# A change to a kernel

A Trainium2 kernel in raw Bass. Each change is traced through the code before it is run; then its result is given, and at the end why.

## The inputs

From the reference program:

~~~python
D_MODEL = 1024
BATCH = 1
SEQ = 256
DEPTH = 2
N_HEADS = 8
N_KV_HEADS = 2
HEAD_DIM = 64
ATTN_WIDTH = N_HEADS * HEAD_DIM
KV_WIDTH = N_KV_HEADS * HEAD_DIM
WINDOW = 128
ROT_DIM = HEAD_DIM // 4
ROPE_THETA = 500000.0
HGRN_HEADS = 4
HGRN_HEAD_DIM = 128
HGRN_WIDTH = HGRN_HEADS * HGRN_HEAD_DIM
CHUNK = 64
NORM_EPS = 1e-6
MASK_VALUE = -1e30
SPLITS = (ATTN_WIDTH, KV_WIDTH, KV_WIDTH, ATTN_WIDTH,
          HGRN_WIDTH, HGRN_WIDTH, HGRN_WIDTH, HGRN_WIDTH,
          D_MODEL, D_MODEL)
IN_WIDTH = 2 * ATTN_WIDTH + 2 * KV_WIDTH + 4 * HGRN_WIDTH + 2 * D_MODEL
DEPTH_2 = 1
N_ATT_HEADS = 8
ATT_WIDTH = N_ATT_HEADS * HEAD_DIM
Q_BLOCK = 128
CONV_WIDTH = 512
CONV_K = 3
N_GROUPS = 4
EXPERTS_PER_GROUP = 4
N_EXPERTS = N_GROUPS * EXPERTS_PER_GROUP
TOP_K_IN_GROUP = 2
D_EXPERT = 256
PLE_DIM = 256
EPS = 1e-6
NEG_INF = -1e30
PROJ_SIZES = (ATT_WIDTH, ATT_WIDTH, ATT_WIDTH, N_ATT_HEADS,
              CONV_WIDTH, CONV_WIDTH, CONV_WIDTH, D_MODEL, D_MODEL)
def setup_inputs(seed=0):
    out = dict(first_inputs(seed))
    for name, value in second_inputs(seed + 1).items():
        if name != "x":
            out[name + "_2"] = value
    return out
def setup_inputs(seed=0):
    import zlib
    import numpy as np
    out = dict(_drawn_inputs(seed))
    spreads = {}
    factors = {'attn_sinks': 8.0,
     'lb_logits': 6.515,
     'q_norm_g_2': 3.968,
     'k_norm_g_2': 4.785,
     'b_rg_2': 3.176,
     'b_re_2': 21.435,
     'ple_norm_g_2': 6.364}
    for name, (base, spread) in spreads.items():
        noise = np.random.default_rng([zlib.crc32(name.encode()), seed]).standard_normal(out[name].shape)
        drawn = base * np.exp(spread * noise) if base else spread * noise
        out[name] = __import__('jax').numpy.asarray(drawn.astype(out[name].dtype))
    for name, factor in factors.items():
        out[name] = (out[name] * factor).astype(out[name].dtype)
    return out
~~~

## The kernel

This version passes the check below. Parts that the changes do not touch are left out, as marked.

~~~python
from contextlib import ExitStack
import numpy as np
import concourse.bass as bass
from concourse import mybir
F32 = mybir.dt.float32
F32R = mybir.dt.float32r
I32 = mybir.dt.int32
U8 = mybir.dt.uint8
U32 = mybir.dt.uint32
ALU = mybir.AluOpType
ACT = mybir.ActivationFunctionType
AX = mybir.AxisListType.X
P = 128
TT = 2
D = 1024
HEAD = 64
KT = D // P
W = 512
# ... lines 19 to 27 left out
B1_TILES = []
# ... lines 29 to 33 left out
NT1 = len(B1_TILES)
# ... lines 35 to 84 left out
        self.first = first
        n = len(names)
        self.per = [(n + (p == first)) // 2 for p in range(2)]
    def turn(self, name, layer=0):
# ... lines 89 to 115 left out
def build(nc, A, out):
    ctx = ExitStack()
    with ctx:
# ... lines 119 to 122 left out
        raw = sb("raw", [P, RING, 2048])
        w_hi = sb("w_hi", [P, RING, 2048], F32R)
        w_lo = sb("w_lo", [P, RING, 2048], F32R)
        x = sb("x", [P, TT, D])
        xm = sb("xm", [P, TT * D])
        hT_hi = sb("hT_hi", [P, KT, TT * P], F32R)
        hT_lo = sb("hT_lo", [P, KT, TT * P], F32R)
# ... lines 130 to 154 left out
        ident = sb("ident", [P, P])
# ... lines 156 to 164 left out
        gain = sb("gain", [P, KT])
# ... lines 166 to 215 left out
        E = [xm[:, 0:1024], xm[:, 1024:2048]]
# ... lines 217 to 246 left out
        raws = [raw[:, i, :] for i in range(RING)] + [raw3[:, :]]
        his = [w_hi[:, i, :] for i in range(RING)] + [w_hi3[:, :]]
        los = [w_lo[:, i, :] for i in range(RING)] + [w_lo3[:, :]]
# ... lines 250 to 253 left out
        def part(first, *shape):
# ... lines 255 to 257 left out
            out = small[:, first:first + n]
# ... lines 259 to 269 left out
        by_size, minus_at, before = part(582, 4), part(586, 4), part(594, 4)
# ... lines 271 to 280 left out
        aux = [ctx.enter_context(nc.psum_tensor(f"aux{i}", [P, 1024], F32)) for i in range(2)]
# ... lines 282 to 286 left out
        raw_loaded = [sem(f"raw_loaded{i}") for i in range(RING + 1)]
        hi_split, lo_split, tile_done = sem("hi_split"), sem("lo_split"), sem("tile_done")
# ... lines 289 to 295 left out
        hT_hi_ready, hT_lo_ready = sem("hT_hi_ready"), sem("hT_lo_ready")
        names = ("ident_ready", "iota_ready", "amask_ready", "cols_ready", "setup_pe", "lb_in", "lb_exp",
# ... lines 298 to 301 left out
                 "sinkexp_ready", "pT_ready", "z_ready", "g_ready", "gate_ready", "merged", "osq_ready", "oss_ready",
                 "ostd_ready", "b_ready", "bT_hi_ready", "bT_lo_ready", "a_ready", "aT_hi_ready", "aT_lo_ready",
                 "wf_zero", "wf_hi_ready", "wf_lo_ready", "f_bias_in", "f_abs", "f_exp", "cT_ready", "qsq_ready", "qss_ready",
                 "qstd_ready", "q2_ready", "y_ready", "x1_ready",
                 "pT_lo_ready", "x_part", "wr_ready", "logits_T_ready", "logits_ready", "xT_ready", "x_hi_ready", "x_lo_ready", "router_ready", "shift_ready", "exp_ready",
                 "ffn_gain_in", "iota_done", "consts_ready", "ghot_ready", "rank_ready", "total_ready", "order_ready", "pick_ready", "slot_diag_ready",
# ... lines 308 to 314 stand in the diff
        def tile_width(tile):
            return tile[2] * tile[4]
        rows = [("norm_w", A["norm_w"].rearrange("l (k c) -> (l k) c", c=P)),
                ("lb", A["lb_logits"].rearrange("l (k c) -> (l k) c", c=P)),
                ("hgrn", A["hgrn_norm_w"]),
                ("attn_norm", A["attn_norm_g_2"].rearrange("(k c) -> k c", c=P)),
# ... lines 321 to 328 left out
                dst = colrows[a:a + COL_COUNT[name], :]
                if src.shape[1] < P:
                    dst = dst.rearrange("r (two c) -> r two c", two=2)
                    src = src.unsqueeze(1).broadcast_to([1, 2, HEAD])
                engine.dma_start(dst, src).then_inc(loaded, 16)
# ... lines 334 to 339 stand in the diff
        def _(sp):
            def load(t, halves, sofar):
                sp.wait_ge(lo_split, sofar + 1)
                sp.sem_inc(S["load_begun"], 1)
                (dst, src), second = halves
                if t % NT1 in (0, 1):
                    sp.dma_start(dst, src).then_inc(S["half_loaded%d" % (t % NT1)], 16)
                    sp.sem_inc(raw_loaded[slot(t)], 16)
                else:
                    sp.dma_start(dst, src).then_inc(raw_loaded[slot(t)], 16)
                sp.dma_start(*second).then_inc(raw_loaded[slot(t)], 16)
            def halves(t, tile, layer=None):
                matrix, k0, nk, col, width = tile
                w = A[matrix] if layer is None else A[matrix][layer]
                src = w[k0 * P:(k0 + nk) * P, col:col + width].rearrange("(k p) n -> p k n", p=P)
                dst = raws[slot(t)][:, 0:nk * width].rearrange("p (k n) -> p k n", n=width)
                return [(dst[:, 0:nk // 2], src[:, 0:nk // 2]), (dst[:, nk // 2:nk], src[:, nk // 2:nk])]
            def load_late(t, halves_):
                if slot_before(t) in WHOLE_TILES:
                    sp.wait_ge(tile_done, RING + slot_before(t) + 1)
                elif slot_before(t) is not None:
                    sp.wait_ge(lo_split, RING + nth_split(slot_before(t)) + 1)
                else:
                    sp.wait_ge(S["router_ready"], 1)
                for dst, src in halves_:
                    sp.dma_start(dst, src).then_inc(raw_loaded[slot(t)], 16)
            def expert_halves(t, e, part):
                if part == "down":
                    src = A["w_down_2"][e].rearrange("(p k) n -> p (k n)", k=2)
                    return [(raws[slot(t)][:, i * D:(i + 1) * D], src[:, i * D:(i + 1) * D]) for i in range(2)]
                dst = raws[slot(t)].rearrange("p (m n) -> p m n", m=2)
                c = slice(part * D, (part + 1) * D)
# ... lines 372 to 383 stand in the diff
                sp.dma_start(bias[:, a:a + n], src.partition_broadcast(P)).then_inc(in_small, 16)
            sp.dma_start(wf[:], A["w_in_2"][:, 1536:1544].rearrange("(k p) n -> p k n", p=P)).then_inc(in_small, 16)
            sp.dma_start(wr[:, :, 0:4], A["w_rg_2"].rearrange("(k p) n -> p k n", p=P)).then_inc(in_small, 16)
            sp.dma_start(wr[:, :, 4:20], A["w_re_2"].rearrange("(k p) n -> p k n", p=P)).then_inc(in_small, 16)
            for i in range(NT2):
                load(T2 + i, halves(T2 + i, B2_TILES[i]), T2 + i)
                if i == 0:
                    sp.wait_ge(hT_lo_ready, 4 * KT)
                    sp.dma_start(fw, A["final_norm_w"].partition_broadcast(P)).then_inc(in_fw, 16)
                if i == 1:
                    sp.wait_ge(S["b_ready"], 2)
                    sp.dma_start(p_tok, A["p_2"].rearrange("(t p) n -> p t n", p=P)).then_inc(in_p, 16)
# ... lines 396 to 398 left out
            sp.wait_ge(S["order_ready"], 1)
            first = []
            for key in EXPERT_TILES:
                kind, s = key
                t = AT_TILE[key]
                if kind == "up0" and s < 4:
                    first.append(sp.value_load(order_i[0:1, s:s + 1], min_val=0, max_val=3))
                part = {"up0": 0, "up1": 1, "down": "down"}[kind]
                pieces = expert_halves(t, first[s % 4] * 4 + s // 4, part)
                if t == TM + 1:
                    sp.wait_ge(lo_split, RING + slot_before(t) + 1)
                    for half in range(2):
                        for dst, src in pieces:
                            c = slice(half * W, (half + 1) * W)
                            sp.dma_start(dst[:, c], src[:, c]).then_inc(S["first_loaded%d" % half], 16)
                    sp.sem_inc(raw_loaded[slot(t)], 32)
                else:
                    load_late(t, pieces)
            for i, tile in enumerate(group_tiles("w_pg_2", 0, W, KT) + group_tiles("w_pg_2", W, W, KT)):
                load_late(TG + i, halves(TG + i, tile))
            for i, (tt, a, b) in enumerate(OUT_PIECES):
                sp.wait_ge(S["final_ready"], i + 1)
                sp.dma_start(out[tt * P:(tt + 1) * P, a:b], x[:, tt, a:b]).then_inc(S["out_done"], 16)
            sp.wait_ge(S["out_done"], 16 * len(OUT_PIECES))
        @block.gpsimd
        def _(pool):
            angle_count = [0]
            def step(ins):
                angle_count[0] += 1
                ins.then_inc(S["angle_chain"], 1)
                pool.wait_ge(S["angle_chain"], angle_count[0])
            def rope_angles():
# ... lines 431 to 438 left out
                step(pool.tensor_scalar(rope_t[:, 1], rope_t[:, 1], 12582912.0, None, ALU.subtract))
# ... lines 440 to 451 left out
            pool.memset(ident[:], 0.0).then_inc(S["pool_chain"], 1)
# ... lines 453 to 485 left out
            pool.affine_select(out=sel3, in_=sel3, compare_op=ALU.not_equal, fill=-1.0, base=-64,
                               pattern=[[-1, 8], [0, P]], channel_multiplier=1).then_inc(S["selneg_ready"], 1)
            pool.affine_select(out=tri[:, 0:P], in_=tri[:, 0:P], compare_op=ALU.is_ge, fill=0.0, base=0,
                               pattern=[[1, P]], channel_multiplier=-1).then_inc(S["tri_ready"], 1)
# ... lines 490 to 494 left out
            def late_low(tt):
                return pool.tensor_tensor(of_x(x_lo, tt), x[:, tt, W:2 * W].rearrange("p (q k) -> p q k", k=KT),
                                          of_x(x_hi, tt).bitcast(F32), ALU.subtract).then_inc(S["x_lo_ready"], 1)
# ... lines 498 to 503 left out
            pool.tensor_tensor(hT_quarter[:, :, :], hT_hi[:, :, 192:256].bitcast(F32), hT_lo[:, :, 192:256].bitcast(F32), ALU.add
                               ).then_inc(S["quarter_ready"], 1)
        @block.tensor
        def _(pe):
            pe.sem_inc(tile_done, RING)
            for p in range(2):
                pe.sem_inc(mm_free[p], 1)
                pe.sem_inc(aux_free[p], 1)
# ... lines 512 to 519 left out
            def use_tile(t, sofar, body, n, width=2048, first_half=None):
                if first_half is None:
                    pe.wait_ge(lo_split, sofar + (RING + 1))
# ... lines 523 to 528 left out
            def first_products(dst, w, acts, acts_wait, first_half):
                for k in range(2):
                    if first_half == 1 and k == 0:
                        pe.wait_ge(S["first_quarter"], 1)
                    else:
                        pe.wait_ge(S["half_hi"], first_half)
# ... lines 535 to 540 left out
                pe.wait_ge(S["half_lo"], first_half)
                for k in range(2):
                    for c in range(4):
                        pe.matmul(dst[:, c * 256:(c + 1) * 256], w[1][:, k, c * P:(c + 1) * P], acts[0][:, k, :],
                                  start=False, stop=False, skip_group_check=True)
            def group_T(tiles, first, sofar, acts, turn, acts_wait=None, between=None, mid=None, first_half=None):
                pair, value = turn
                pe.wait_ge(mm_free[pair], value)
# ... lines 549 to 558 stand in the diff
                                pe.wait_ge(lo_split, sofar + (RING + 2))
                            if first_half is not None and j == 0 and k < 2:
                                if k == 0:
                                    first_products(mm[pair], parts, acts, acts_wait, first_half)
                                continue
                            if acts_wait is not None:
# ... lines 565 to 570 left out
                    use_tile(first + j, sofar + j, body, W, first_half=first_half)
                    if between is not None:
                        between(j)
            def group(tiles, first, sofar, lhs, turn, lhs_wait=None, between=None, mid=None, in_aux=False, first_half=None, mid_at=2):
# ... lines 575 to 577 left out
                for j, tile in enumerate(tiles):
# ... lines 579 to 581 left out
                    def body(parts):
                        for k in range(nk):
                            if first_half is not None and k == 0:
                                pe.wait_ge(S["half_lo"], first_half + j)
                            if first_half is not None and k == 2:
                                pe.wait_ge(lo_split, sofar + (RING + 1 + j))
                            if mid is not None and j == 0 and k == mid_at:
                                mid()
                            if lhs_wait is not None:
# ... lines 591 to 596 left out
                    use_tile(first + j, sofar + j, body, n, nk * n, first_half)
                    if between is not None:
# ... lines 599 to 605 left out
            def transposes(turn, blocks):
                ps = begin(turn)
                for i, b in enumerate(blocks):
                    last = pe.transpose(ps[:, i * P:(i + 1) * P], b, ident[:])
                end(turn, last)
            def x_transposes(turn, h, halves):
                if halves is not None:
                    pe.wait_ge(x_ready, halves)
                transposes(turn, [x[:, tt, k * P:(k + 1) * P] for k in range(4 * h, 4 * h + 4) for tt in range(TT)])
            def h_transposes(turn, n, halves, c):
                pe.wait_ge(S["merged"], n)
                mine = by_half_of(halves, c)
# ... lines 618 to 624 left out
            hT, aT, bT = (hT_hi, hT_lo), (aT_hi, aT_lo), (bT_hi, bT_lo)
# ... lines 626 to 670 left out
            def keep_busy(times):
                for i in range(times):
                    pe.matmul(aux[0][:, W:W + P], ident[:], ident[:], start=True, stop=True)
            pe.wait_ge(S["ident_ready"], 1)
            keep_busy(4)
            pe.wait_ge(in_norm_w, 16)
            pe.transpose(mm[1][:, 0:2 * KT], colrows[0:2 * KT, :], ident[0:2 * KT, 0:2 * KT]).then_inc(S["setup_pe"], 1)
            keep_busy(2)
            pe.wait_ge(in_x[0], 16)
# ... lines 680 to 686 stand in the diff
            keep_busy(2)
            for L in range(2):
                def job(name):
                    return AUX1.turn(name, L)
                def level(j):
# ... lines 692 to 746 left out
                def col_transposes():
                    if L == 0:
                        pe.wait_ge(in_rows, 16 * 9)
                        pe.transpose(mm[1][:, W:W + N_COLS], colrows, ident[0:N_COLS, 0:N_COLS]).then_inc(S["setup_pe"], 1)
# ... lines 751 to 784 left out
                for i, name in enumerate(("o0", "o1")):
# ... lines 786 to 788 left out
                    if i == 0:
                        pe.sem_inc(aux_ready[AUX1.turn("O0")[0]], 1)
# ... lines 791 to 807 left out
            def scores2(u):
                if u == 0:
# ... lines 810 to 812 left out
                    pe.wait_ge(S["selneg_ready"], 1)
# ... lines 814 to 897 left out
            pe.wait_ge(lo_split, TM + RING + 1)
# ... lines 899 to 939 left out
            def up(s, part):
                t = AT_TILE["up%d" % part, s]
                if t in WHOLE_TILES:
                    pe.wait_ge(raw_loaded[slot(t)], 32 * loads_of(t))
                    if s == 3 and part == 0:
                        pe.wait_ge(S["quarter_ready"], 1)
                elif s > 0:
                    pe.wait_ge(lo_split, nth_split(t) + RING + 1)
# ... lines 948 to 961 left out
                for k in range(4):
                    if s == 0:
                        pe.wait_ge(hT_lo_ready, 6 * KT + 4 * part + k + 1)
                        if k < 3:
                            pe.wait_ge(S["quarter_lo"], 3 * part + k + 1)
                        else:
                            pe.wait_ge(lo_split, t + RING + 1)
# ... lines 969 to 985 left out
            def down(s):
                t = AT_TILE["down", s]
                pe.wait_ge(lo_split, nth_split(t) + RING + 1)
# ... lines 989 to 1062 left out
        def _(act):
            act.sem_inc(hi_split, RING)
# ... lines 1065 to 1068 left out
            def link(ins):
                chain[0] += 1
                ins.then_inc(S["act_chain"], 1)
                act.wait_ge(S["act_chain"], chain[0])
            def release(ins, free, value, event):
                ins.then_inc(free, 1)
                act.wait_ge(free, value + 1)
                act.sem_inc(event, 1)
            def hi(t, width, sofar, loads):
                act.wait_ge(raw_loaded[slot(t)], loads)
                act.wait_ge(tile_done, sofar + 1)
                act.activation(w_hi[:, slot(t), 0:width], raw[:, slot(t), 0:width], ACT.Copy).then_inc(hi_split, 1)
            def hi_in_halves(t, sofar, loads, stage):
                act.wait_ge(S["half_loaded%d" % (t % NT1)], stage * 16 + 16)
                act.wait_ge(tile_done, sofar + 1)
                act.activation(w_hi[:, slot(t), 0:1024], raw[:, slot(t), 0:1024], ACT.Copy).then_inc(S["half_hi"], 1)
                act.wait_ge(raw_loaded[slot(t)], loads)
                act.activation(w_hi[:, slot(t), 1024:2048], raw[:, slot(t), 1024:2048], ACT.Copy).then_inc(hi_split, 1)
            def squares(h, halves):
                if halves is not None:
                    act.wait_ge(x_ready, halves)
# ... lines 1090 to 1093 left out
                if h == 0:
                    link(act.activation(st[:, 4:6], st[:, 0:2], ACT.Identity, bias=one[:, 0:1], scale=1.0 / D))
            def root():
                for tt in range(TT):
                    ins = act.activation(st[:, 6 + tt:7 + tt], st[:, 2 + tt:3 + tt], ACT.Sqrt, bias=st[:, 4 + tt:5 + tt],
                                         scale=1.0 / D)
                ins.then_inc(std_ready, 1)
            def split_T(turn, h, gains, use):
                pair, value = turn
                act.wait_ge(aux_ready[pair], value)
                for k in range(4):
                    act.activation(hT_hi[:, 4 * h + k, :], aux[pair][:, k * 256:(k + 1) * 256], ACT.Copy,
                                   scale=gains[:, 4 * h + k:4 * h + k + 1]).then_inc(hT_hi_ready, 1)
            def split_H(turn, c):
                pair, value = turn
                act.wait_ge(aux_ready[pair], value)
                for j in range(2):
                    k = 4 * c + 2 * j
                    act.activation(hT_hi[:, k:k + 2, :].rearrange("p k t -> p (k t)"), aux[pair][:, j * W:(j + 1) * W], ACT.Copy
                                   ).then_inc(hT_hi_ready, 2)
# ... lines 1114 to 1121 left out
            def copy_out(dst, turn, width, event, func=ACT.Copy, **kw):
                pair, value = turn
                act.wait_ge(aux_ready[pair], value)
                ins = act.activation(dst, aux[pair][:, 0:width], func, **kw)
                release(ins, aux_free[pair], value, event)
            def gains_of(name):
# ... lines 1128 to 1142 stand in the diff
            squares(0, None)
            hi_in_halves(1, 1, 32, 0)
            split_T(AUX1.turn("N1"), 1, gain, 0)
            for L in range(2):
                def per(i):
                    return L * (32 * NT1 // RING) + 32 * (i // RING + 1)
                def layer_hi(i):
                    if i >= NT1:
                        hi_in_halves(i, L * NT1 + i, per(i), L + 1)
                    else:
                        hi(i, tile_width(B1_TILES[i]) if i < NT1 else 2048, L * NT1 + i, per(i))
# ... lines 1154 to 1161 left out
                def sigmoids():
# ... lines 1163 to 1165 left out
                    act.activation(kTh[:], fT, ACT.Sigmoid, scale=-1.0).then_inc(S["sig_ready"], 1)
                def logarithms():
                    for h in range(4):
                        c = slice(h * 256, (h + 1) * 256)
                        ins = act.activation(logf[:, c], E[0][:, c], ACT.Ln, scale=lcols[:, 4 + h:5 + h],
                                             bias=lcols[:, h:h + 1])
                    ins.then_inc(S["log_ready"], 1)
                def mm_out(name, dst, event, func=ACT.Copy):
                    pair, value = MM1.turn(name, L)
                    act.wait_ge(S["r_ready"], L + 1)
                    act.wait_ge(tile_done, L * NT1 + (LAST1[name] + RING + 1))
                    for tt in range(TT):
                        ins = act.activation(dst[:, tt, :], mm[pair][:, tt * W:(tt + 1) * W], func, scale=r[:, tt:tt + 1])
# ... lines 1179 to 1185 left out
                def quad_exp():
                    act.wait_ge(S["D_ready"], level_count("quad", L))
                    act.activation(fT, logf, ACT.Exp, scale=-1.0)
# ... lines 1189 to 1193 left out
                def kv_out():
                    pair, value = MM1.turn("kv", L)
                    act.wait_ge(S["k_taken"], L + 1)
                    for tt in range(TT):
                        ins = act.activation(v_sb[:, tt, :], mm[pair][:, tt * W + P:tt * W + 2 * P], ACT.Copy,
                                             scale=r[:, tt:tt + 1])
                    release(ins, mm_free[pair], value, S["v_ready"])
                def q_out():
                    pair, value = MM1.turn("q", L)
                    act.wait_ge(tile_done, L * NT1 + (LAST1["q"] + RING + 1))
# ... lines 1204 to 1221 left out
                def b_split():
                    pair, value = AUX1.turn("BT", L)
                    act.wait_ge(aux_ready[pair], value)
                    act.activation(bT_hi[:, :, :].rearrange("p a b -> p (a b)"), aux[pair][:, :], ACT.Copy,
                                   scale=lcols[:, 8:9]).then_inc(S["bT_hi_ready"], 1)
                def a_split():
                    act.wait_ge(S["a_ready"], L + 1)
                    act.activation(aT_hi[:, :, :], a_T, ACT.Copy).then_inc(S["aT_hi_ready"], 1)
                def spread_near():
                    act.wait_ge(S["near_ready"], L + 1)
                    for n in range(4):
                        rows_ = slice(32 * n, 32 * n + 32)
                        act.activation(acc[rows_, :].rearrange("p (i t) -> p i t", i=8)[:, :, rows_],
                                       near[rows_, :].rearrange("p (i t) -> p i t", i=8), ACT.Copy).then_inc(S["near_spread"], 1)
# ... lines 1236 to 1246 left out
                steps = {
# ... lines 1248 to 1266 left out
                    29: [lambda: act.wait_ge(S["gain_now"], L + 2), lambda: split_T(AUX1.turn("N0", L), 0, gain, L * 2 + 2),
# ... lines 1268 to 1281 left out
            act.activation(by_half(wf_hi), wf_twice, ACT.Copy).then_inc(S["wf_hi_ready"], 1)
# ... lines 1283 to 1285 left out
            def second_root():
# ... lines 1287 to 1290 left out
                act.activation(st[:, 6:8], st[:, 0:2], ACT.Sqrt, bias=one[:, 0:1], scale=1.0 / D).then_inc(std_ready, 1)
# ... lines 1292 to 1297 left out
            def gate(name, gates):
# ... lines 1299 to 1301 left out
                for tt in range(TT):
                    ins = act.activation(dst[:, tt * W:(tt + 1) * W], mm[pair][:, tt * W:(tt + 1) * W], ACT.Sigmoid,
                                         scale=r[:, tt:tt + 1])
# ... lines 1305 to 1309 left out
            def head_norm(i, name):
# ... lines 1311 to 1313 left out
                for tt in range(TT):
                    ins = act.activation(E[0][:, tt * W:(tt + 1) * W], mm[pair][:, tt * W:(tt + 1) * W], ACT.Square,
                                         scale=r[:, tt:tt + 1])
# ... lines 1317 to 1322 left out
            def split_out(dst, name, width, event):
                pair, value = AUX2.turn(name)
                act.wait_ge(aux_ready[pair], value)
                act.activation(dst, aux[pair][:, 0:width], ACT.Copy).then_inc(event, 1)
            def unit_high(u):
                pair, value = AUX2.turn(f"V{u}")
                act.wait_ge(aux_ready[pair], value)
                act.activation(unit_of(aT_hi, u), unit_psum(aux[pair], u), ACT.Copy).then_inc(S["aT_hi_ready"], 1)
            def y_split():
                act.wait_ge(S["y_ready"], 1)
                act.activation(bT_hi[:, :, :].rearrange("p a b -> p (a b)"), kTh[:], ACT.Copy).then_inc(S["bT_hi_ready"], 1)
# ... lines 1334 to 1352 left out
            def hi_late(t):
                if t in WHOLE_TILES:
                    return
                act.wait_ge(raw_loaded[slot(t)], 32 * loads_of(t))
# ... lines 1357 to 1360 left out
                act.activation(his[slot(t)], raws[slot(t)], ACT.Copy).then_inc(hi_split, 1)
# ... lines 1362 to 1404 left out
            def gathered_high(pair_):
                act.wait_ge(S["gather_ready"], pair_ + 1)
                for kk in (2 * pair_, 2 * pair_ + 1):
                    act.activation(hT_hi[:, kk, :], mm[kk // 4][:, kk % 4 * 256:(kk % 4 + 1) * 256], ACT.Copy,
                                   scale=ffn_gain[:, kk:kk + 1]).then_inc(hT_hi_ready, 1)
# ... lines 1410 to 1415 left out
            act.wait_ge(S["first_loaded1"], 32)
# ... lines 1417 to 1420 left out
            act.wait_ge(raw_loaded[slot(TM + 2)], 32 * loads_of(TM + 2))
# ... lines 1422 to 1443 left out
            def eT_high(s):
                act.wait_ge(S["eT_ready"], s + 1)
                dst, src = eT_part(bT_hi if s % 2 else aT_hi, s)
                act.activation(dst, src, ACT.Copy).then_inc(S["eT_hi_ready"], 1)
            def y_high(w, c):
                cs = slice(c * W, (c + 1) * W)
                act.activation(y_hi[w][:, cs], mm[w][:, cs], ACT.Copy).then_inc(S["y_hi_ready"], 1)
# ... lines 1451 to 1472 left out
            for kk in range(KT):
                if kk % 2 == 0:
                    act.wait_ge(S["tail_T_ready"], kk // 2 + 1)
                act.activation(hT_hi[:, kk, :], tail_T(kk), ACT.Copy, scale=gains_of("ple_norm")[:, kk:kk + 1]
                               ).then_inc(hT_hi_ready, 1)
# ... lines 1478 to 1483 left out
            for tt in range(TT):
                act.activation(pg[:, tt, 0:W], aux[0][:, tt * W:(tt + 1) * W], ACT.Sigmoid, scale=r[:, tt:tt + 1]
                               ).then_inc(S["pg_ready"], 1)
            for i, (tt, a, b) in enumerate(LAST_PIECES):
# ... lines 1488 to 1491 left out
                act.activation(pg[:, tt, W + a:W + b], last_out[i], ACT.Sigmoid, scale=r[:, tt:tt + 1]
                               ).then_inc(S["pg_ready"], 1)
        @block.vector
        def _(dve):
            chain = [0]
            def link(ins):
                chain[0] += 1
                ins.then_inc(S["dve_chain"], 1)
                dve.wait_ge(S["dve_chain"], chain[0])
            def release(ins, free, value, event=None):
                ins.then_inc(free, 1)
                dve.wait_ge(free, value + 1)
                if event is not None:
                    dve.sem_inc(event, 1)
            def tt_(out_, a, b, op):
                return dve.tensor_tensor(out_, a, b, op)
# ... lines 1508 to 1514 left out
            def hold(ins):
                setup_count[0] += 1
                ins.then_inc(S["setup_chain"], 1)
                dve.wait_ge(S["setup_chain"], setup_count[0])
# ... lines 1519 to 1532 left out
            dve.sem_inc(lo_split, RING)
            def low(t, width, sofar):
                dve.wait_ge(hi_split, sofar + RING + 1)
                tt_(w_lo[:, slot(t), 0:width], raw[:, slot(t), 0:width], w_hi[:, slot(t), 0:width].bitcast(F32), ALU.subtract
                    ).then_inc(lo_split, 1)
            def low_first_half(t, n):
                dve.wait_ge(S["half_hi"], n + 1)
                tt_(w_lo[:, slot(t), 0:1024], raw[:, slot(t), 0:1024], w_hi[:, slot(t), 0:1024].bitcast(F32), ALU.subtract
                    ).then_inc(S["half_lo"], 1)
            def low_second_half(t, sofar):
                dve.wait_ge(hi_split, sofar + RING + 1)
                tt_(w_lo[:, slot(t), 1024:2048], raw[:, slot(t), 1024:2048], w_hi[:, slot(t), 1024:2048].bitcast(F32), ALU.subtract
                    ).then_inc(lo_split, 1)
            link(dve.memset(one[:, 0:1], EPS))
            link(dve.memset(one[:, 1:2], 1.0))
            dve.sem_inc(S["consts_ready"], 1)
# ... lines 1549 to 1556 left out
            dve.sem_inc(S["gain_now"], 1)
            level_masks()
            def compute_r(v):
                dve.wait_ge(std_ready, v + 1)
                link(dve.reciprocal(r[:], st[:, 6:8]))
                dve.sem_inc(S["r_ready"], 1)
# ... lines 1563 to 1574 left out
            def scaled(dst, turn, done, event):
                pair, value = turn
                dve.wait_ge(tile_done, done)
                ins = tt_(by_4(dst), by_4(mm[pair][:, :]), rB4, ALU.mult)
                release(ins, mm_free[pair], value, event)
            def rest_T(turn, h, gains, use):
                pair, value = turn
                dve.wait_ge(aux_ready[pair], value)
                for k in range(4):
                    kk = 4 * h + k
                    if k % 2 == 0:
                        dve.wait_ge(hT_hi_ready, use * KT + (kk + 2))
                    dve.scalar_tensor_tensor(out=hT_lo[:, kk, :], in0=aux[pair][:, k * 256:(k + 1) * 256],
                                             scalar=gains[:, kk:kk + 1], in1=hT_hi[:, kk, :].bitcast(F32),
                                             op0=ALU.mult, op1=ALU.subtract).then_inc(hT_lo_ready, 1)
                dve.wait_ge(hT_lo_ready, use * KT + (4 * h + 4))
                dve.sem_inc(aux_free[pair], 1)
# ... lines 1592 to 1602 left out
            def softmax_in(u, n, turn, sinks):
# ... lines 1604 to 1612 left out
                ins = tt_(dst, src, mask_of(u, sinks is None), ALU.add)
                release(ins, aux_free[pair], value)
                link(dve.tensor_reduce(ast[:, 0, a:a + nh], dst, AX, ALU.max))
                if sinks is not None:
# ... lines 1617 to 1619 left out
                if sinks is not None:
                    link(tt_(paired(ast[:, 3, a:a + nh]), hs, paired(ast[:, 1, a:a + nh]), ALU.add))
                    dve.sem_inc(S["sinkexp_in"], 1)
                dve.sem_inc(S["S_ready"], 1)
            def softmax_norm(u, n, sinks):
# ... lines 1625 to 1627 left out
                if sinks is not None:
# ... lines 1629 to 1634 left out
            def merge(turn, done, gate, c, n, other=None):
                pair, value = turn
                dve.wait_ge(tile_done, done)
# ... lines 1638 to 1641 left out
                if other is not None:
                    link(tt_(mine, mine, by_half_of(other, c), ALU.add))
                    dve.sem_inc(S["merged"], 1)
            def rest_H(turn, c, use):
                pair, value = turn
                dve.wait_ge(aux_ready[pair], value)
                for j in range(2):
                    k = 4 * c + 2 * j
                    dve.wait_ge(hT_hi_ready, use * KT + (k + 2))
                    tt_(hT_lo[:, k:k + 2, :].rearrange("p k t -> p (k t)"), aux[pair][:, j * W:(j + 1) * W],
                        hT_hi[:, k:k + 2, :].rearrange("p k t -> p (k t)").bitcast(F32), ALU.subtract).then_inc(hT_lo_ready, 2)
                dve.wait_ge(hT_lo_ready, use * KT + (4 * c + 4))
                dve.sem_inc(aux_free[pair], 1)
            def add_x(turn, done, c, banks=mm, free=mm_free):
                pair, value = turn
                dve.wait_ge(tile_done, done)
                cs = slice(c * W, (c + 1) * W)
# ... lines 1659 to 1681 stand in the diff
                dve.sem_inc(x_ready, 1)
            low_first_half(1, 1)
            rest_T(AUX1.turn("N1"), 1, gain, 0)
            low_second_half(1, 1)
            def take_cols():
                dve.wait_ge(S["setup_pe"], 2)
                hold(dve.tensor_copy(cols[:], mm[1][:, W:W + N_COLS]))
                dve.sem_inc(S["cols_ready"], 1)
# ... lines 1690 to 1692 left out
                tt_(hst[:, 8:12], lb0, hst[:, 16:20], ALU.subtract)
                hold(tt_(hst[:, 12:16], lb1, hst[:, 16:20], ALU.subtract))
                dve.sem_inc(S["lb_in"], 1)
            def bounds():
# ... lines 1697 to 1701 left out
                tt_(lcols_all[:, 0, 0:4], lower, lower, ALU.subtract)
                dve.tensor_copy(lcols_all[:, 0, 8:9], cols[:, COL_AT["hgrn"]:COL_AT["hgrn"] + 1])
                hold(dve.memset(lcols_all[:, 0, 4:8], 1.0))
                hold(tt_(lcols_all[:, 0, 4:8], lcols_all[:, 0, 4:8], lcols_all[:, 0, 0:4], ALU.subtract))
                dve.wait_ge(in_sinks, 16)
            def later_gains():
                a = COL_AT["norm_w"]
                for layer in range(2):
                    dve.tensor_copy(gains_all[:, layer, :], cols[:, a + layer * KT:a + (layer + 1) * KT])
# ... lines 1711 to 1715 left out
                hold(tt_(lcols_all[:, 1, 0:4], hst[:, 16:20], lower, ALU.subtract))
                hold(ts_(lcols_all[:, 1, 4:8], lcols_all[:, 1, 0:4], -1.0, ALU.mult, 1.0, ALU.add))
            for L in range(2):
                def layer_low(i):
                    if i >= NT1:
                        low_first_half(i, L * 2 + (i - NT1 + 2))
                        low_second_half(i, L * NT1 + i)
                    else:
                        low(i, tile_width(B1_TILES[i]) if i < NT1 else 2048, L * NT1 + i)
# ... lines 1725 to 1734 left out
                dve.sem_inc(S["layer_cols"], 1)
                sinks = lcols[:, LAYER_COLS - 8:LAYER_COLS]
                def by_feature_out(name, dst, event=None):
                    scaled(dst, MM1.turn(name, L), L * NT1 + (LAST1[name] + RING + 1), event)
                def f_clamp():
# ... lines 1740 to 1742 left out
                    dve.sem_inc(S["fT_ready"], 1)
# ... lines 1744 to 1755 left out
                def quad_diffs():
                    p4 = pre[:, :].rearrange("p (n m) -> p n m", m=4)
                    mid = E[0][:, 0:256].unsqueeze(2)
# ... lines 1759 to 1766 left out
                def level_diffs(j):
                    m = 1 << (j - 1)
                    e = E[j % 2 == 0]
                    if j < 8:
# ... lines 1771 to 1773 left out
                        mid = pv_[:, :, 0, m - 1:m].broadcast_to([P, nb, m])
# ... lines 1775 to 1798 left out
                def take_level(j):
                    pair, value = AUX1.turn(f"L{j}", L)
                    dve.wait_ge(aux_ready[pair], value)
                    dve.sem_inc(S["level_seen"], 1)
# ... lines 1803 to 1829 left out
                def k_rope():
                    pair, value = MM1.turn("kv", L)
                    dve.wait_ge(tile_done, L * NT1 + (LAST1["kv"] + RING + 1))
# ... lines 1833 to 1836 left out
                    dve.sem_inc(S["k_taken"], 1)
# ... lines 1838 to 1842 left out
                def hgrn_norm():
# ... lines 1844 to 1846 left out
                    dve.sem_inc(S["oss_ready"], 1)
# ... lines 1848 to 1864 left out
                def a_rest():
                    dve.wait_ge(S["aT_hi_ready"], L + 1)
                    tt_(aT_lo[:, :, :], a_T, aT_hi[:, :, :].bitcast(F32), ALU.subtract).then_inc(S["aT_lo_ready"], 1)
# ... lines 1868 to 1873 left out
                def unit_out(u):
# ... lines 1875 to 1878 left out
                    if u == 2:
                        dve.sem_inc(S["a_ready"], 1)
                def next_gain():
                    link(dve.tensor_copy(gain[:].unsqueeze(1), gains_all[:, L + 1:L + 2, :]))
                    dve.sem_inc(S["gain_now"], 1)
# ... lines 1884 to 1887 left out
                steps = {
# ... lines 1889 to 1908 left out
                    28: [lambda: add_x(AUX1.turn("O0", L), L * NT1 + (LAST1["o0"] + RING + 1), 0, aux, aux_free),
                         lambda: dve.sem_inc(x_ready, 1), next_gain],
                    29: [lambda: rest_T(AUX1.turn("N0", L), 0, gain, L * 2 + 2)],
                    30: [lambda: add_x(MM1.turn("o1", L), L * NT1 + (LAST1["o1"] + RING + 1), 1),
                         lambda: dve.sem_inc(x_ready, 1)],
# ... lines 1914 to 1924 left out
            tt_(by_half(wf_lo), wf_twice, by_half(wf_hi).bitcast(F32), ALU.subtract).then_inc(S["wf_lo_ready"], 1)
# ... lines 1926 to 2302 left out
~~~

## The check

Each version is built for the chip and then run in the instruction-level simulator with its race detector on. The run must end, and the outputs must be finite and agree with the reference within bounds. A version can fail by a data race, a semaphore race, a deadlock, NaN or inf, wrong values, a read of memory that it has not written, or a refusal by the build. The simulator fills memory that was never written with NaN and refuses most reads of bytes that still belong to an earlier tile. The race detector takes semaphore waits and drains, with what follows from them, as order. Queue order serves between TensorE's matmuls and transposes, except in the row-tile case below; on another engine it does not order a compute instruction's write after an earlier compute instruction's read, whatever the distance. It also counts as data races, when nothing orders them, two engines on one PSUM bank and 32-partition quadrant, reads included; two matmuls from different row tiles of one tiling mode into one bank and quadrant; and two Pool instructions in which different Q7 cores both read or both write the same 16 partitions, the cores being counted from each operand's start partition. A wait on an engine's compute instruction covers its earlier compute instructions. Most reads of SBUF or PSUM bytes last written under another tensor's name are refused, padding included.

## Change 1, to the kernel above

~~~diff
--- before.py
+++ after.py
@@ -308,7 +308,7 @@
                  "weights_ready", "slots_ready", "slots_taken", "gather_ready", "ple_done", "ple_taken",
                  "pick_T_ready", "quarter_ready", "sil_ready", "hid_ready", "eT_ready", "eT_hi_ready", "eT_lo_ready", "y_hi_ready", "y_lo_ready",
                  "scatter_ready", "y_half", "tail_T_ready", "pg_half",
-                 "pg_ready", "final_ready", "out_done", "selneg_ready", "tri_ready", "setup_chain", "angle_chain", "level_seen", "load_begun", "first_loaded0", "first_loaded1", "quarter_hi", "quarter_lo", "half_loaded0", "half_loaded1", "first_quarter", "x_half_T", "half_hi", "half_lo",
+                 "pg_ready", "final_ready", "out_done", "selneg_ready", "tri_ready", "setup_chain", "angle_chain", "level_seen", "load_begun", "first_loaded0", "first_loaded1", "quarter_hi", "quarter_lo", "half_loaded0", "half_loaded1", "first_piece", "first_quarter", "x_half_T", "half_hi", "half_lo",
                  "dve_chain", "act_chain", "pool_chain")
         S = {n: sem(n) for n in names}
         block = ctx.enter_context(nc.Block())
@@ -334,6 +334,8 @@
         def load_x(engine, h):
             c = slice(h * W, (h + 1) * W)
             engine.dma_start(x[:, :, c], A["x"].rearrange("(t p) d -> p t d", p=P)[:, :, c]).then_inc(in_x[h], 16)
+        def first_T(k):
+            return aux[0][:, 0:256] if k == 1 else aux[1][:, k * 256:(k + 1) * 256]
         def by_half_of(t, c):
             return t[:, 4 * c:4 * c + 4, :].rearrange("p k t -> p (k t)")
         @block.sync
@@ -372,12 +374,18 @@
                 return [(dst[:, i], A[m][e].rearrange("(p k) n -> p (k n)", k=KT)[:, c])
                         for i, m in enumerate(("w_gate_2", "w_up_2"))]
             load_x(sp, 0)
+            first, second = halves(0, B1_TILES[0], 0)
+            sp.wait_ge(lo_split, 1)
+            sp.sem_inc(S["load_begun"], 1)
+            for k in range(2):
+                sp.dma_start(first[0][:, k], first[1][:, k]).then_inc(S["first_piece"] if k == 0 else S["half_loaded0"], 16)
+            sp.sem_inc(raw_loaded[0], 16)
+            sp.dma_start(*second).then_inc(raw_loaded[0], 16)
+            load_x(sp, 1)
             for layer in range(2):
                 for i in range(NT1):
-                    load(i, halves(i, B1_TILES[i], layer), layer * NT1 + i)
-                    if i == 0:
-                        if layer == 0:
-                            load_x(sp, 1)
+                    if (layer, i) != (0, 0):
+                        load(i, halves(i, B1_TILES[i], layer), layer * NT1 + i)
             for h in range(2):
                 sp.dma_start(f_bias[64 * h:64 * h + 8, :], A["b_f_2"].unsqueeze(1)).then_inc(S["f_bias_in"], 16)
             for a, n, src in ((8, 4, A["b_rg_2"]), (12, 16, A["b_re_2"])):
@@ -549,10 +557,10 @@
                 for j in range(len(tiles)):
                     def body(parts):
                         for k in range(4):
+                            if mid is not None and j == 0 and k == 2:
+                                mid()
                             if first_half is not None and j == 0 and k == 2:
                                 pe.wait_ge(lo_split, sofar + (RING + 1))
-                            if mid is not None and j == 0 and k == 2:
-                                mid()
                             if first_half is not None and j == 1 and k == 0:
                                 pe.wait_ge(S["half_lo"], first_half + 1)
                             if first_half is not None and j == 1 and k == 2:
@@ -680,7 +688,7 @@
             begin((1, 1))
             for k in range(4):
                 for tt in range(TT):
-                    last = pe.transpose(aux[1][:, k * 256 + tt * P:k * 256 + (tt + 1) * P], x[:, tt, k * P:(k + 1) * P], ident[:])
+                    last = pe.transpose(first_T(k)[:, tt * P:(tt + 1) * P], x[:, tt, k * P:(k + 1) * P], ident[:])
                 if k == 1:
                     last.then_inc(S["x_half_T"], 1)
             end((1, 1), last)
@@ -1128,15 +1136,15 @@
                 return cols[:, COL_AT[name]:COL_AT[name] + KT]
             act.wait_ge(S["gain_now"], 1)
             def first_high(k):
-                act.activation(hT_hi[:, k, :], aux[1][:, k * 256:(k + 1) * 256], ACT.Copy, scale=gain[:, k:k + 1]).then_inc(hT_hi_ready, 1)
+                act.activation(hT_hi[:, k, :], first_T(k), ACT.Copy, scale=gain[:, k:k + 1]).then_inc(hT_hi_ready, 1)
             act.wait_ge(S["x_half_T"], 1)
             first_high(0)
-            first_high(1)
-            act.wait_ge(S["half_loaded0"], 16)
+            act.wait_ge(S["first_piece"], 16)
             act.activation(w_hi[:, 0, 0:W], raw[:, 0, 0:W], ACT.Copy).then_inc(S["first_quarter"], 1)
             act.wait_ge(aux_ready[1], 1)
             first_high(2)
             first_high(3)
+            act.wait_ge(S["half_loaded0"], 16)
             act.activation(w_hi[:, 0, W:1024], raw[:, 0, W:1024], ACT.Copy).then_inc(S["half_hi"], 1)
             act.wait_ge(raw_loaded[0], 32)
             act.activation(w_hi[:, 0, 1024:2048], raw[:, 0, 1024:2048], ACT.Copy).then_inc(hi_split, 1)
@@ -1659,23 +1667,23 @@
                 ins = tt_(x[:, :, cs], x[:, :, cs], banks[pair][:, :].rearrange("p (t n) -> p t n", t=TT), ALU.add)
                 release(ins, free[pair], value)
             def first_low(k):
-                dve.wait_ge(hT_hi_ready, k + 1)
-                dve.scalar_tensor_tensor(out=hT_lo[:, k, :], in0=aux[1][:, k * 256:(k + 1) * 256], scalar=gain[:, k:k + 1],
+                dve.scalar_tensor_tensor(out=hT_lo[:, k, :], in0=first_T(k), scalar=gain[:, k:k + 1],
                                          in1=hT_hi[:, k, :].bitcast(F32), op0=ALU.mult, op1=ALU.subtract).then_inc(hT_lo_ready, 1)
             dve.wait_ge(S["x_half_T"], 1)
+            dve.tensor_scalar(hT_hi[:, 1, :], first_T(1), gain[:, 1:2], None, ALU.mult).then_inc(hT_hi_ready, 1)
             dve.wait_ge(hT_hi_ready, 2)
             first_low(0)
             first_low(1)
             dve.wait_ge(S["first_quarter"], 1)
             tt_(w_lo[:, 0, 0:W], raw[:, 0, 0:W], w_hi[:, 0, 0:W].bitcast(F32), ALU.subtract)
+            dve.wait_ge(S["half_hi"], 1)
+            tt_(w_lo[:, 0, W:1024], raw[:, 0, W:1024], w_hi[:, 0, W:1024].bitcast(F32), ALU.subtract).then_inc(S["half_lo"], 1)
             dve.wait_ge(aux_ready[1], 1)
             dve.wait_ge(hT_hi_ready, 4)
             first_low(2)
             first_low(3)
             dve.wait_ge(hT_lo_ready, 4)
             dve.sem_inc(aux_free[1], 1)
-            dve.wait_ge(S["half_hi"], 1)
-            tt_(w_lo[:, 0, W:1024], raw[:, 0, W:1024], w_hi[:, 0, W:1024].bitcast(F32), ALU.subtract).then_inc(S["half_lo"], 1)
             low_second_half(0, 0)
             for h in range(2):
                 dve.wait_ge(in_x[h], 16)
~~~

### Trace

1. Hunks in order.
 a. A new semaphore name, "first_piece".
 b. `first_T(k)`: k=1 maps to aux[0][:,0:256]; the others stay in aux[1].
 c. SP: tile 0 of layer 0 is loaded inline, with its first half in two DMAs (first_piece, half_loaded0). Then come the second half and `load_x(sp, 1)`.
 d. `group_T`: `mid()` moves before the lo_split wait at j=0, k=2.
 e. PE: the first transposes go to `first_T(k)`.
 f. ACT: `first_high(1)` is dropped; a first_piece wait is added and the half_loaded0 wait moves down.
 g. DVE: it produces hT_hi[:,1] itself and increments hT_hi_ready. The half_lo product moves ahead of first_low(2), and the per-k hT_hi_ready wait inside first_low goes away.

2. Hunk c. Do the counts still agree? `first[0][:, k]` is [128,512] of the view [P,2,512]. k=0 adds 16 to first_piece and k=1 adds 16 to half_loaded0. `sp.sem_inc(raw_loaded[0], 16)` plus the second half gives 32, as `act.wait_ge(raw_loaded[0], 32)` asks. half_loaded0 reaches 16 in layer 0, so a later stage 1 wait of 32 is met only after the next load to it. The loop skips only (0,0), and lo_split starts at RING, so `sp.wait_ge(lo_split, 1)` falls through. The names `first, second` are rebound later as `first = []`, after their last use. The counts agree.

3. Are the raw bytes ordered? The ACT copy of raw[:,0,0:W] follows first_piece at 16, a full DMA count. The copy of W:1024 follows half_loaded0 at 16. Each semaphore has a single DMA in flight at this point, so neither wait can be met by a stranger. Ordered.

4. Hunk e, banks. aux[i] is 1024 fp32, or two 2 KiB banks. k=0 lies in aux[1] bank 0, k=1 in aux[0] bank 0, and k=2,3 in aux[1] bank 1. `keep_busy` writes aux[0][:,W:W+P], which is aux[0] bank 1. After x_half_T, ACT reads aux[1] bank 0 and DVE reads aux[0] bank 0, while PE writes aux[1] bank 1. The Trainium skill's PSUM page names a collision per bank and quadrant; these are disjoint. DVE's first_low(0) reads aux[1] bank 0 after `dve.wait_ge(hT_hi_ready, 2)`. ACT increments in order with A0 first, and DVE supplies at most one, so any two increments include A0. No collision there.

5. Who next writes aux[0] bank 0? begin((1,1)) guards only aux[1], so aux[0] carries an unreleased reader. The N1 transposes are presumably issued by `mid()`; that line is left out. In the printed loop mid stands at k == 2, after `first_products` at k == 0, which contains `pe.wait_ge(S["half_lo"], first_half)`. half_lo is incremented by DVE's W:1024 subtraction, queued after first_low(1). A wait on that instruction covers the earlier DVE reads of aux[0]. If N1 uses aux[1] instead, aux_free[1] guards it. Closed by the half_lo wait.

6. Hunk d, deadlock. Can mid, now ahead of lo_split, wait on something behind it? It needs x half 1, which SP issues right after tile 0 with no wait on PE and which DVE passes on by `x_ready` after `low_second_half(0, 0)`, and possibly aux_free[1]. DVE gives that after first_low(3), which needs aux_ready[1] and four hT_hi_ready counts, none behind mid. ACT's half_hi needs aux_ready[1] and half_loaded0. No cycle is seen.

7. Hunk g, operands. `dve.tensor_scalar(hT_hi[:, 1, :], first_T(1), gain[:, 1:2], None, ALU.mult)` has one PSUM input, an SBUF [P,1] scalar and an SBUF output, which VectorE may do. gain was written by DVE before `dve.sem_inc(S["gain_now"], 1)`; the exact write line is left out, but ACT's own use rests on that semaphore. The output is F32R, as w_hi's is.

8. hT_hi_ready now has two producers. Increments: A0 (ACT, k=0), D1 (DVE, k=1), A2 and A3 (ACT, k=2,3). What separates D1 from A2? A0 and D1 both start from x_half_T at 1. ACT then waits first_piece at 16 and `act.wait_ge(aux_ready[1], 1)`, the latter from PE's end of the transposes, which needs nothing from DVE. No wait on ACT's path between A0 and A2 involves D1. So A2 may complete before D1.

9. Run `dve.wait_ge(hT_hi_ready, 2)` by hand. Usual schedule: A0 gives 1, D1 gives 2, and the wait passes. Other schedule: A0 gives 1, A2 gives 2, and the wait passes with D1 still in the pipe. Then first_low(1) reads `hT_hi[:, 1, :]`, which D1 has not finished writing. Does DVE queue order close it? The Trainium skill's VectorE page says the pipeline drain does not make a same-engine read-after-write safe without a semaphore. Here the only semaphore is this one, and it may be filled by A2. The wait can be met by different increments.

10. PE's side. Before, all four counts came from ACT in k order, so a count of k+1 named tile k. Now a count of 1 may be D1 without A0, and a count of 2 may be A0 and A2 without D1. The acts_wait lines are left out, so their thresholds cannot be checked. The first_quarter wait follows A0 on ACT, which covers k=0. At k=1 the half_hi wait follows A3 on ACT, so with A0, A2 and A3 a threshold of 2 would not prove D1. The later half_lo wait covers D1 only for the products after it.

11. The remaining wait, `dve.wait_ge(hT_hi_ready, 4)`, needs all four increments, so first_low(2) and first_low(3) are sound. Later uses count from KT up, after D1. The moved W:1024 subtraction follows half_hi at 1, and low_second_half follows hi_split. These hold.

12. Weighing. Loads, banks, the mid move and the slot reuse close. The fault is hT_hi_ready: two engines increment it without mutual order, and an intermediate threshold on it (2 on DVE) can be filled by either. On the usual timing the values would be right, so the detector is what should speak. It should report the semaphore before any wrong value. A data race on hT_hi[:,1] is the same fault under another name, ranked second. The forecast is a semaphore race on hT_hi_ready.

Verdict before the run: it fails with a semaphore race (chance of passing: 17 in 100).

### Result

The version failed with a semaphore race.

~~~text
SemaphoreRace: Activation (I-5712) increments semaphore 124:hT_hi_ready from 2 to 3 and is not ordered after DVE (I-6793)'s wait for it >= 2, which can be met by DVE (I-6791) (incremented it to 2) and also by this update: on hardware the wait may pass after either.
~~~

## Trying a fix

Steps 8 and 9 found it: I-6791 is the DVE `tensor_scalar` giving count 2, I-6793 DVE's wait for 2, and I-5712 ACT's `first_high(2)`, raising 2 to 3. The repair must order A0, D1, A2 as increments, which also settles step 10's PE thresholds.

~~~diff
--- before.py
+++ after.py
@@ -1143,4 +1143,5 @@
             act.activation(w_hi[:, 0, 0:W], raw[:, 0, 0:W], ACT.Copy).then_inc(S["first_quarter"], 1)
             act.wait_ge(aux_ready[1], 1)
+            act.wait_ge(hT_hi_ready, 2)
             first_high(2)
             first_high(3)
@@ -1671,6 +1672,7 @@
                                          in1=hT_hi[:, k, :].bitcast(F32), op0=ALU.mult, op1=ALU.subtract).then_inc(hT_lo_ready, 1)
             dve.wait_ge(S["x_half_T"], 1)
-            dve.tensor_scalar(hT_hi[:, 1, :], first_T(1), gain[:, 1:2], None, ALU.mult).then_inc(hT_hi_ready, 1)
-            dve.wait_ge(hT_hi_ready, 2)
+            link(dve.tensor_scalar(hT_hi[:, 1, :], first_T(1), gain[:, 1:2], None, ALU.mult))
+            dve.wait_ge(hT_hi_ready, 1)
+            dve.sem_inc(hT_hi_ready, 1)
             first_low(0)
             first_low(1)
~~~

`link` proves the DVE product complete, the wait for 1 puts its count after A0, and ACT's wait for 2 puts A2 after both. Any threshold then names fixed producers. ACT's new wait needs only `x_half_T` and the DVE product, so no cycle appears. The remaining risk lies in left-out lines: the N1 transposes' reuse of `aux[0]`, or another user of `dve_chain`. Both look unlikely to fail. Chance of passing: 87 in 100.

The patched version passed the check.

The pass confirms that the reported pair is ordered. The patch cures the fault, though it was not run on a chip. It gives up the overlap of `first_high(2)` with DVE's tile 1, which share no data. The forecast's "needs only `x_half_T` and the DVE product" is false: the count of 2 also needs ACT's tile 0, itself behind `gain_now`. "The repair must order A0, D1, A2" is also too strict for the reported race: A2 had only to come after D1 or after DVE's wait for 2. Placing D1's count after A0 is not needed for the reported race; in the patch DVE's wait for 1 also orders `first_low(0)` after ACT's tile 0. That PE's thresholds are settled rests on left-out acts_wait lines.

## Why change 1 failed

The rule comes from the check: an increment that a wait did not count is safe when it is ordered after the wait, or after the increments that the wait counted. Before the change ACT made all four increments in tile order, so each count named one tile.

On a chip, in the swapped order, `first_low(1)` would follow its producer with only `first_low(0)` between. The VectorE page says that one intervening DVE op removed the stale read it measured, so actual harm there is not settled (not run).

The trace in hindsight. The forecast was right, by the right cause. Steps 8 and 9 decided it. Step 4 holds: DVE supplies only D1 and ACT's increments begin with A0, so any two include A0. Step 11 is false in "Later uses count from KT up": `rest_T` for N1 waits for 6 and 8, but on DVE it follows the wait for 4, so the conclusion stands. Step 5 on where N1 lands and step 10 on the acts_wait thresholds rested on left-out lines. The message settles the doubt about `hT_hi_ready` at 2; it does not settle step 10. Step 12's second-ranked race on `hT_hi[:,1]` is closed in the patched version, which holds DVE by `link`.

To carry over. To be checked when a change moves one of several equal increments of a counting semaphore to a second engine is every intermediate threshold: the increments that a wait does not count must be ordered after that wait or after the increments it counts, or the wait can be met without one of the increments it counts.
